# A change to a kernel

A Trainium2 kernel in Tile. Each change is traced through the code before it is run; then its result is given, and at the end why.

## The inputs

From the reference program:

~~~python
D_MODEL = 1024
BATCH = 1
SEQ = 512
DEPTH = 2
MLA_HEADS = 8
MLA_NOPE_DIM = 128
MLA_ROPE_DIM = 64
MLA_V_DIM = 128
MLA_Q_RANK = 384
MLA_KV_RANK = 256
ROPE_THETA = 10000.0
SWA_Q_HEADS = 16
SWA_KV_HEADS = 4
SWA_HEAD_DIM = 64
WINDOW = 128
REL_BUCKETS = 32
REL_MAX_DIST = 128
D_FF = 4 * D_MODEL
BLOCK = 128
LN_EPS = 1e-5
RMS_EPS = 1e-6
kernel_name = 'yoco_mla_swa_sink_t5_deepnorm'
_drawn_inputs = setup_inputs
def setup_inputs(seed: int = 0) -> dict:
    key = jax.random.key(seed)
    ks = jax.random.split(key, 20)
    n_a = DEPTH // 2
    n_b = DEPTH - n_a
    beta = (8 * DEPTH) ** -0.25
    f32 = jnp.float32
    def nrm(k, shape, fan_in, gain=1.0):
        return jax.random.normal(k, shape, f32) * (gain * fan_in ** -0.5)
    in_w = MLA_Q_RANK + MLA_KV_RANK + MLA_ROPE_DIM
    kv_k = nrm(ks[8], (D_MODEL, 1, SWA_KV_HEADS * SWA_HEAD_DIM), D_MODEL)
    kv_v = nrm(ks[9], (D_MODEL, 1, SWA_KV_HEADS * SWA_HEAD_DIM), D_MODEL, beta)
    return {
        'x': jax.random.normal(ks[0], (BATCH, SEQ, D_MODEL), f32),
        'mla_w_in': nrm(ks[1], (n_a, D_MODEL, in_w), D_MODEL),
        'mla_g_q': 1.0 + 0.05 * jax.random.normal(ks[2], (n_a, MLA_Q_RANK), f32),
        'mla_g_kv': 1.0 + 0.05 * jax.random.normal(ks[3], (n_a, MLA_KV_RANK), f32),
        'mla_w_uq': nrm(ks[4], (n_a, MLA_Q_RANK, MLA_HEADS, MLA_NOPE_DIM + MLA_ROPE_DIM), MLA_Q_RANK),
        'mla_w_uk': nrm(ks[5], (n_a, MLA_KV_RANK, MLA_HEADS, MLA_NOPE_DIM), MLA_KV_RANK),
        'mla_w_uv': nrm(ks[6], (n_a, MLA_KV_RANK, MLA_HEADS, MLA_V_DIM), MLA_KV_RANK, beta),
        'mla_w_o': nrm(ks[7], (n_a, MLA_HEADS * MLA_V_DIM, D_MODEL), MLA_HEADS * MLA_V_DIM, beta),
        'kv_w_shared': jnp.concatenate([kv_k, kv_v], axis=1).reshape(D_MODEL, 2 * SWA_KV_HEADS * SWA_HEAD_DIM),
        'swa_w_q': nrm(ks[10], (n_b, D_MODEL, SWA_Q_HEADS * SWA_HEAD_DIM), D_MODEL),
        'swa_sinks': 0.5 * jax.random.normal(ks[11], (n_b, SWA_Q_HEADS), f32),
        'swa_w_o': nrm(ks[12], (n_b, SWA_Q_HEADS * SWA_HEAD_DIM, D_MODEL), SWA_Q_HEADS * SWA_HEAD_DIM, beta),
        'rel_bias': 0.5 * jax.random.normal(ks[13], (REL_BUCKETS, SWA_Q_HEADS), f32),
        'mlp_w_up': nrm(ks[14], (DEPTH, D_MODEL, D_FF), D_MODEL),
        'mlp_w_down': nrm(ks[15], (DEPTH, D_FF, D_MODEL), D_FF, beta),
        'ln_mix_g': 1.0 + 0.05 * jax.random.normal(ks[16], (DEPTH, D_MODEL), f32),
        'ln_mix_b': 0.02 * jax.random.normal(ks[17], (DEPTH, D_MODEL), f32),
        'ln_mlp_g': 1.0 + 0.05 * jax.random.normal(ks[18], (DEPTH, D_MODEL), f32),
        'ln_mlp_b': 0.02 * jax.random.normal(ks[19], (DEPTH, D_MODEL), f32),
    }
def setup_inputs(seed=0):
    import zlib
    import numpy as np
    out = dict(_drawn_inputs(seed))
    spreads = {}
    factors = {'mla_g_q': 8.0, 'mla_g_kv': 8.0, 'mla_w_uk': 2.722, 'swa_sinks': 22.926, 'rel_bias': 4.223}
    for name, (base, spread) in spreads.items():
        noise = np.random.default_rng([zlib.crc32(name.encode()), seed]).standard_normal(out[name].shape)
        drawn = base * np.exp(spread * noise) if base else spread * noise
        out[name] = __import__('jax').numpy.asarray(drawn.astype(out[name].dtype))
    for name, factor in factors.items():
        out[name] = (out[name] * factor).astype(out[name].dtype)
    return out
~~~

## The kernel

This version passes the check below. Parts that the changes do not touch are left out, as marked.

~~~python
import math
from contextlib import ExitStack
import numpy as np
import concourse.bass as bass
from concourse import mybir
F32 = mybir.dt.float32
F32R = mybir.dt.float32r
AF = mybir.ActivationFunctionType
ALU = mybir.AluOpType
PSUM = bass.MemoryType.PSUM
DRAM = bass.MemoryType.DRAM
P = 128
D = 1024
S = 512
NT = S // P
KD = D // P
QR, KVR = 384, 256
H = 8
NOPE, ROPE = 128, 64
FF = 4096
NFF = 4
SQH, SKVH, SHD = 16, 4, 64
GRP = SQH // SKVH
ALPHA = math.sqrt(2.0)
MLA_SCALE = (NOPE + ROPE) ** -0.5
SWA_SCALE = SHD ** -0.5
NEG = -3.0e38
LN_EPS, RMS_EPS = 1e-5, 1e-6
BANDW = 384
POOL_O, POOL_SO = (0, 2), (0, 1, 2)
# ... lines 31 to 37 stand in the diff
def build(tc, nc, io, out):
    with ExitStack() as top:
        cp = top.enter_context(tc.tile_pool(name="cp", bufs=1))
        wp = top.enter_context(tc.tile_pool(name="wp", bufs=1))
        xp = top.enter_context(tc.tile_pool(name="xp", bufs=1))
        sp = top.enter_context(tc.tile_pool(name="sp", bufs=1))
        ps = top.enter_context(tc.tile_pool(name="ps", bufs=1, space=PSUM))
        dr = top.enter_context(tc.tile_pool(name="dr", bufs=1, space=DRAM))
        n_names = [0]
        lo, hi = slice(0, 64), slice(64, 128)
        def nm(s):
            n_names[0] += 1
            return f"{s}_{n_names[0]}"
        def bank(cols=512, tag="mm", bufs=6):
            return ps.tile([P, cols], F32, tag=tag, bufs=bufs, name=nm(tag), padded_shape=[P, 512])
        def tbank():
            return bank(512, "tr", 2)
        def f32(ap):
            return ap.bitcast(F32)
        def split(dst_h, dst_l, src, engine=None, keep=False):
            high = nc.scalar.activation(dst_h, src, AF.Copy)
            if keep:
                pe(high)
            low = (engine or nc.vector).tensor_sub(dst_l, src, f32(dst_h))
            if pinned[0] and engine in (None, nc.vector):
                pe(low)
            return high, low
        def behind(pair):
            both = ExitStack()
            for ins in pair or ():
# ... lines 68 to 71 left out
        pinned = [False]
        def pin(ins):
            if pinned[0]:
                pe(ins)
        def group(dst, pairs, first=True, last=True, **kw):
            for i, (st, mv) in enumerate(pairs):
                pe(nc.tensor.matmul(
                    dst, st, mv, start=first and i == 0, stop=last and i == len(pairs) - 1, **kw
                ))
        def three(sh, sl, mh, ml):
            return [(sh, mh), (sh, ml), (sl, mh)]
        stream, off_ring = [], []
        fetchers, at_hand, fetched = {}, {}, set()
        def tiles_of_weights(aside=None):
            if aside:
                return aside()
            wh = wp.tile([P, 1024], F32R, tag="wh", bufs=4, name=nm("wh"))
            wl = wp.tile([P, 1024], F32R, tag="wl", bufs=4, name=nm("wl"))
            return wh, wl
        def raw_tile():
            return wp.tile([P, 1024], F32, tag="raw", bufs=2, name=nm("raw"))
        def queue(name, ap, low=nc.vector):
            index = len(stream)
            def make(pieces=1, between=None):
                cols = ap.shape[-1]
                raw = at_hand.pop(index) if index in at_hand else raw_tile()
                wh, wl = tiles_of_weights()
                for j in range(pieces):
                    c = slice(j * cols // pieces, (j + 1) * cols // pieces)
                    if between:
                        between(j)
                    if index not in fetched:
                        pe(nc.sync.dma_start(raw[:, c], ap[:, c]))
                    split(wh[:, c], wl[:, c], raw[:, c], low)
                return wh, wl
            def fetch(raw):
                at_hand[index] = raw
                fetched.add(index)
                pe(nc.sync.dma_start(raw[:, : ap.shape[-1]], ap))
            fetchers[index] = fetch
            stream.append((name, make))
            off_ring.append(False)
        def aside_of(i):
            mp = mlp_pool[0]
            if i == 3:
                return [mp.tile([P, 1024], F32R, tag=tag, bufs=1, name=nm("w_" + tag)) for tag in ("a11", "a21")]
            tag, bufs = (("fac", 3), ("quada", 1), ("quadb", 1))[i]
# ... lines 119 to 125 stand in the diff
                    if (key, a) == ("U", "a"):
                        quads[a] = xp.tile([P, 4, 512], F32, tag="xt", bufs=8, name=nm("wq"))
                    elif (key, a) == ("U", "b"):
                        quads[a] = xtok.tile([P, 4, 512], F32, tag="gb", bufs=1, name=nm("wq"))
                    else:
                        quads[a] = mlp_pool[0].tile([P, 4, 512], F32, tag="quad" + a, bufs=1, name=nm("wq"))
                return quads[a][:, 2 * jp : 2 * jp + 2, :]
            def flat(ap):
# ... lines 134 to 141 stand in the diff
            def loaded(a, jp, at, *more, aside=None):
                pe(nc.sync.dma_start(half(a, jp), chunk(*at, jp)))
                return grown(a, jp, *more, aside=aside)
            def alone(jp, aside=None):
                raw = raw_tile()
                pe(nc.sync.dma_start(raw.rearrange("p (a b) -> p a b", a=2), chunk(1, 0, jp)))
                wh, wl = tiles_of_weights(aside)
                split(wh, wl, raw)
                return wh, wl
            of = {
# ... lines 152 to 158 stand in the diff
            }
            def add(n, asides=(None, None)):
                for jp, aside in enumerate(asides):
                    make = (lambda jp=jp, aside=aside: of[n](jp, aside)) if aside else (lambda jp=jp: of[n](jp))
                    stream.append((name, make))
                    off_ring.append(aside is not None)
            return add
        def steps_of():
            rows = [(-1, FIRST_STEPS)] + [(q, STEPS) for q in range(NFF - 2)] + [(NFF - 2, LAST_STEPS)]
            for q, row in rows:
                for x in row.split():
                    yield x[0], q + ("'" in x), int(x[-1])
        for kp in range(4):
            queue("w_kv", io["w_kv"][kp])
        for kp in range(4):
            queue("w_q", io["w_q"][kp])
        queue("w_uv", io["w_uv"][0])
        queue("w_h", io["w_h"][0])
        queue("w_qr", io["w_qr"][0], nc.gpsimd)
        queue("w_qr", io["w_qr"][1][:, 0:512], nc.gpsimd)
        for h in range(1, H):
            if h == 4:
                queue("w_uv", io["w_uv"][1])
            queue("w_h", io["w_h"][h], nc.gpsimd)
        for c in range(8):
            queue("w_o", io["w_o"][c], nc.gpsimd if c in POOL_O else nc.vector)
        holds = []
        def mlp_stream(l):
            holds.append(len(stream) + 1)
            def up(q):
                return lambda r, c, jp: io["up"][
                    l, q * 8 + 4 * c + 2 * jp : q * 8 + 4 * c + 2 * jp + 2, :, r * 512 : (r + 1) * 512
                ].rearrange("c p x -> p c x")
            def down(q):
                return lambda r, c, jp: io["down"][l, q * 8 + 4 * c + 2 * (1 - r) + jp].rearrange(
# ... lines 194 to 207 stand in the diff
        first_sq = len(stream)
        for m in range(8):
            queue("w_sq", io["w_sq"][m], nc.gpsimd if m else nc.vector)
            if m == 0:
                for half_ in range(2):
                    queue("w_v", io["w_v"][half_])
        for c in range(8):
            queue("w_so", io["w_so"][c], nc.gpsimd if c in POOL_SO else nc.vector)
        mlp_stream(1)
        ready = {}
        state = {"next": 0, "at": 0, "hold": 0}
        AHEAD = 4
        def prep(i, *pieces):
            name, make = stream[i]
            ready[i] = (name, *make(*pieces))
        def prepare(n):
            state["hold"] += n
            while state["next"] < state["hold"]:
                prep(state["next"])
                state["next"] += 1
        def weights(name):
            i = state["at"]
            state["at"] += 1
            while state["next"] < len(stream):
                on_ring = len([j for j in range(i, state["next"] + 1) if not off_ring[j]])
                if on_ring > AHEAD or state["next"] >= state["hold"] or (off_ring[state["next"]] and mlp_pool[0] is None):
                    break
                prep(state["next"])
                state["next"] += 1
            got, wh, wl = ready.pop(i)
            assert got == name
            return wh, wl
        def xt_pair():
            hs = [xp.tile([P, 4, S], F32R, tag="xt", bufs=8, name=nm("xth")) for _ in range(2)]
            ls = [xp.tile([P, 4, S], F32R, tag="xt", bufs=8, name=nm("xtl")) for _ in range(2)]
            return hs, ls
        class Feat:
            def __init__(self):
                self.hs, self.ls = xt_pair()
            def h(self, k, cols=slice(0, S)):
                return self.hs[k // 4][:, k % 4, cols]
            def l(self, k, cols=slice(0, S)):
                return self.ls[k // 4][:, k % 4, cols]
            def turn(self, t):
                turn_tokens(t, self)
        zeros = cp.tile([P, P + 512], F32R, name="zeros")
        nc.gpsimd.memset(f32(zeros), 0.0)
        b = bank()
        group(b, [(zeros[:, :P], zeros[:, P:])] * WARM)
        x0 = Feat()
        xraw = [xp.tile([P, 4, S], F32, tag="xt", bufs=8, name=nm("xraw")) for _ in range(2)]
        def load_x(k, n):
            at = k // 4, slice(k % 4, k % 4 + n)
            src = xraw[at[0]][:, at[1], :]
            pe(nc.sync.dma_start(src, io["xT"][:, k : k + n, :]))
            split(x0.hs[at[0]][:, at[1], :], x0.ls[at[0]][:, at[1], :], src)
        state["hold"] = len(stream)
        prep(0, 2, lambda j: load_x(j, 1))
        spare = [xp.tile([P, 2, 1024], F32, tag="xt", bufs=8, name=nm("spare")) for _ in range(2)]
# ... lines 267 to 286 left out
        half = cp.tile([P, 1], F32, name="half")
# ... lines 288 to 294 left out
        xs = [None] * NT
        def load_gb(g, b):
            gb = xtok.tile([P, 2, D], F32, tag="gb", bufs=1, name=nm("gb"))
# ... lines 298 to 300 left out
        def layer_norm(t, gb, dst):
            x = xs[t]
            mv = sp.tile([P, 2], F32, tag="mv", bufs=4, name=nm("mv"))
            pin(nc.vector.bn_aggr(mv, stats[t]))
            stats[t] = None
            v = sp.tile([P, 1], F32, tag="v", bufs=8, name=nm("v"))
            pin(nc.vector.tensor_scalar(v, mv[:, 1:2], LN_EPS, None, ALU.add))
            r = rsqrt_of(v)
            pin(nc.vector.scalar_tensor_tensor(x, x, mv[:, 0:1], gb[:, 0, :], ALU.subtract, ALU.mult))
            n = 2 if dst is None and t == NT - 1 else 1
            for i in range(n):
                c = slice(i * D // n, (i + 1) * D // n)
                pin(nc.vector.scalar_tensor_tensor(x[:, c], x[:, c], r, gb[:, 1, c], ALU.mult, ALU.add))
                if dst is None:
                    nc.sync.dma_start(out[t * P : (t + 1) * P, c], x[:, c])
        def turn_tokens(t, dst):
            tk = slice(t * P, (t + 1) * P)
            for n in range(2):
                pt = tbank().rearrange("p (a b) -> p a b", a=4)
                for a in range(4):
                    k = n * 4 + a
                    pe(nc.tensor.transpose(pt[:, a, :], xs[t][:, k * P : (k + 1) * P], ident))
                split(dst.hs[n][:, :, tk], dst.ls[n][:, :, tk], pt)
        class Pair:
            def __init__(self, hs, ls):
                self.hs, self.ls = hs, ls
            def h(self, k, cols):
                return self.hs[k // 4][:, k % 4, cols]
            def l(self, k, cols):
                return self.ls[k // 4][:, k % 4, cols]
        class TokMajor:
            def __init__(self, src, evac, name):
                self.src, self.evac, self.name = src, evac, name
                self.w, self.b, self.done = [], {}, set()
            def group(self, b, t, kp, w, cols=slice(0, 512)):
                tk = slice(t * P, (t + 1) * P)
                wh, wl = w
                for kk in range(2):
                    k, c = 2 * kp + kk, slice(kk * 512 + cols.start, kk * 512 + cols.stop)
                    group(b, three(self.src.h(k, tk), self.src.l(k, tk), wh[:, c], wl[:, c]), k == 0, k == 7)
            def part(self, t, kp):
                while len(self.w) <= kp:
                    self.w.append(weights(self.name))
                if t not in self.b:
                    self.b[t] = bank()
                self.group(self.b[t], t, kp, self.w[kp])
                self.done.add((t, kp))
                if kp == 3:
                    self.evac(t, slice(0, 512), self.b[t])
            def finish(self, gb=None, dst=None, early=None):
                for kp in range(4):
                    for t in range(NT):
                        if (t, kp) not in self.done:
                            self.part(t, kp)
                if gb is not None:
                    gb = gb()
                    ws = [weights(self.name) for _ in range(4)]
                    for t in range(NT):
                        n = 2 if dst is None and t == NT - 1 else 1
                        for i in range(n):
                            c = slice(i * 512 // n, (i + 1) * 512 // n)
# ... lines 362 to 372 stand in the diff
                            prepare(early[t])
                        pinned[0] = False
                        if dst is not None and t in (1, 2):
                            with tc.high_priority():
                                dst.turn(t - 1)
                else:
                    bs = [bank() for _ in range(NT)]
                    for kp in range(4):
                        w = weights(self.name)
                        for t in range(NT):
                            self.group(bs[t], t, kp, w)
                    for t in range(NT):
                        self.evac(t, slice(512, D), bs[t])
        def run_steps(units, ahead, scores, turn, mix, fill, per, lag, rest):
            total = sum(f[0] for f in fill)
            n, spent, at = len(units), 0.0, 0
            for u in range(-ahead, n):
# ... lines 390 to 398 left out
                turn(*units[u])
# ... lines 400 to 409 left out
        def count(t, c):
            n = 256 if t == NT - 1 else 512
            if stats[t] is None:
                stats[t] = sp.tile([P, D // n, 6], F32, tag="bn", bufs=4, name=nm("bn"), padded_shape=[P, 4, 6])
            for i in range(c.start // n, c.stop // n):
                pin(nc.vector.bn_stats(stats[t][:, i, :], xs[t][:, i * n : (i + 1) * n]))
        def add_scaled(t, c, b):
            pin(nc.vector.scalar_tensor_tensor(xs[t][:, c], xs[t][:, c], ALPHA, b, ALU.mult, ALU.add))
        def add_plain(t, c, b):
            nc.vector.tensor_add(xs[t][:, c], b, xs[t][:, c])
        def add_scaled_last(t, c, b):
            add_scaled(t, c, b)
            count(t, c)
        def add_last(t, c, b):
            add_plain(t, c, b)
            count(t, c)
        def feat_major(src, w, dst, cols=slice(0, S), ks=range(KD)):
            wh, wl = w
# ... lines 428 to 430 left out
        def begin(src, chunks):
            state["hold"] = len(stream)
            ws = [weights(name) for name, _ in chunks]
            for half_ in range(2):
                cols = slice(half_ * 256, half_ * 256 + 256)
                for i, (_, evac) in enumerate(chunks):
                    b = bank(256)
                    early = half_ == 0 and i == len(chunks) - 1
# ... lines 439 to 447 left out
        class Factors:
# ... lines 449 to 452 left out
            def sum(self, n, a11, a12, a21, a22):
                if n == 5:
                    self.a = self.scratch()
                    nc.vector.tensor_sub(self.a, a21, a22)
                    return self.a
                if n == 3:
                    nc.vector.tensor_sub(self.a, self.a, a11)
                    self.b = self.scratch()
                    nc.vector.tensor_add(self.b, a12, self.a)
                    return self.b
                if n == 7:
                    nc.vector.tensor_sub(self.b, a11, a21)
                    return self.b
                return {1: a11, 2: a12, 4: a22, 6: self.a if n == 6 else None}[n]
        class XFactors(Factors):
# ... lines 468 to 475 left out
                    self.tiles[tile] = xp.tile([P, 2, 4, 256], F32R, tag="xt", bufs=8, name=nm(("xth", "xtl")[p]))
                return self.tiles[tile][:, at[1]]
            def turn(self, t):
                half_, tk = t // 2, slice(t % 2 * P, (t % 2 + 1) * P)
                if t % 2 == 0:
                    self.xf[half_] = self.mp.tile([P, 2, 4, 256], F32R, tag="fac", bufs=3, name=nm("xf"))
                pts = []
                for n in range(2):
                    pt = tbank().rearrange("p (a b) -> p a b", a=4)
                    pts.append(pt)
                    for a in range(4):
                        k = n * 4 + a
                        pe(nc.tensor.transpose(pt[:, a, :], xs[t][:, k * P : (k + 1) * P], ident))
                    if half_ == 0:
                        split(self.part(n + 1, 0)[:, :, tk], self.part(n + 1, 1)[:, :, tk], pt)
                    nc.scalar.activation(f32(self.xf[half_][:, n, :, tk]), pt, AF.Copy)
                if half_ == 1:
                    if t % 2 == 0:
                        self.a = self.scratch()
                    nc.vector.tensor_sub(self.a[:, :, tk], pts[0], f32(self.xf[1][:, 1, :, tk]))
                    split(self.part(5, 0)[:, :, tk], self.part(5, 1)[:, :, tk], self.a[:, :, tk], keep=True)
                if t == NT - 1:
                    state["hold"] = len(stream)
                    quarters = [f32(self.xf[i][:, n]) for i in range(2) for n in range(2)]
                    first = split(self.part(3, 0), self.part(3, 1), self.sum(3, *quarters))
                    with behind(first):
                        for n in (6, 7, 4):
                            split(self.part(n, 0), self.part(n, 1), self.sum(n, *quarters))
                    state["first"] = first
        def mlp(src, gb, dst, mp):
            u2 = [mp.tile([P, 512], F32, name=nm("u2")) for _ in range(2)]
            lows, highs = slice(0, 512), slice(512, D)
            own_bank = {1: 1, 2: 1, 5: 5, 7: 7, 4: 7, 6: 6}
            def take(t, c, b):
                nc.vector.tensor_sub(xs[t][:, c], xs[t][:, c], b)
            class Block:
                def __init__(self, q):
# ... lines 513 to 515 left out
                    self.down = Factors(mp)
                    self.fac = {}
                def bank(self, key, i):
                    if (key, i) not in self.banks:
                        self.banks[key, i] = tbank() if key == ("U", 6) else bank()
                    return self.banks[key, i]
# ... lines 522 to 525 left out
                def up(self, n):
                    w = [weights("up") for _ in range(2)]
                    key = {3: 3}.get(n) or own_bank[n]
                    for j in range(4):
                        b = self.bank(("U", key), j // 2)
                        wh, wl = w[j // 2]
                        for k in range(4):
                            c = slice(j % 2 * 512 + k * P, j % 2 * 512 + (k + 1) * P)
                            group(
                                b[:, j % 2 * 256 : j % 2 * 256 + 256],
                                three(wh[:, c], wl[:, c], src.part(n, 0)[:, k, :], src.part(n, 1)[:, k, :]),
                                n not in (2, 4) and k == 0 and j % 2 == 0, k == 3, skip_group_check=True,
# ... lines 538 to 540 left out
                        if (self.q, j) == (0, 1) and n in (1, 2):
                            with tc.high_priority():
                                src.turn(n + 1)
                def up_out(self, n, i):
                    pairs = slice(2 * i, 2 * i + 2)
                    of = lambda key: self.banks[("U", key), i].rearrange("p (a b) -> p a b", a=2)
                    done = None
                    if n == 1:
                        if i == 0:
                            self.u = self.down.scratch()
                        nc.scalar.activation(self.u[:, pairs], of(1), AF.Copy)
                    elif n == 2:
                        nc.scalar.activation(self.quarter("a12")[:, pairs], of(1), AF.Relu)
                        if i == 1:
                            nc.scalar.activation(self.g["a12"], self.g["a12"], AF.Square)
                    elif n == 6:
                        if i == 0:
                            self.v = self.down.scratch()
                        nc.vector.tensor_add(self.u[:, pairs], of(6), self.u[:, pairs])
                        nc.vector.tensor_sub(self.v[:, pairs], of(5), self.u[:, pairs])
                        done = "a11"
                        nc.vector.tensor_add(self.quarter(done)[:, pairs], of(3), self.v[:, pairs])
                    elif n == 7:
                        done = "a21"
                        nc.vector.tensor_sub(self.quarter(done)[:, pairs], self.v[:, pairs], of(7))
                    elif n == 4:
                        done = "a22"
                        nc.vector.tensor_add(self.quarter(done)[:, pairs], of(7), self.u[:, pairs])
# ... lines 569 to 583 stand in the diff
                    for t in range(2):
                        tk = slice(t * P, (t + 1) * P)
                        b = self.bank(("D", key), t)
                        for m in range(4):
                            wh, wl = w[m // 2]
                            c = slice(m % 2 * 512, (m % 2 + 1) * 512)
                            group(
                                b, three(f[:, 0, m, tk], f[:, 1, m, tk], wh[:, c], wl[:, c]),
                                n not in (2, 3, 4) and m == 0, m == 3, skip_group_check=True,
                            )
                        add = add_scaled if self.q == 0 else add_plain
                        if n == 1 and self.q == 0:
                            nc.vector.tensor_copy(u2[t], b)
                        elif n in (1, 6):
                            nc.vector.tensor_add(u2[t], b, u2[t])
                        elif n == 2:
                            add(t, lows, b)
                        elif n == 5:
                            add(2 + t, highs, b)
                        elif n == 3:
                            add(t, highs, b)
                        elif n == 7:
                            take(2 + t, highs, b)
                        elif n == 4:
                            add(2 + t, lows, b)
            blocks = [Block(q) for q in range(NFF)]
            steps = list(steps_of())
            at = {}
# ... lines 612 to 647 stand in the diff
            const = mp.tile([P, C_ALL], F32, name="const")
            with tc.issue_after(small.ins):
                nc.sync.dma_start(const, io["const"])
            cmask = const[:, C_MASK : C_MASK + 512]
            cos = const[:, C_COS : C_COS + 256].rearrange("p (t d) -> p t d", t=NT)
            sin = const[:, C_SIN : C_SIN + 256].rearrange("p (t d) -> p t d", t=NT)
            ckv_h = mp.tile([P, 2, S], F32R, name="ckv_h")
            ckv_l = mp.tile([P, 2, S], F32R, name="ckv_l")
            khh = mp.tile([P, S], F32R, name="khh")
            kll = mp.tile([P, S], F32R, name="kll")
            cq_h = mp.tile([P, 3, S], F32R, name="cq_h")
            cq_l = mp.tile([P, 3, S], F32R, name="cq_l")
            qrot = mp.tile([P, NT, 512], F32, name="qrot")
            def scratch():
                return mp.tile([P, 512], F32, tag="p", bufs=4, name=nm("p"))
            def normed(b, n):
# ... lines 664 to 667 left out
                nc.vector.tensor_scalar(v, ss, 1.0 / n, RMS_EPS, ALU.mult, ALU.add)
# ... lines 669 to 681 left out
            def rope(dst, src, t, n, other):
                s = src.rearrange("p (h d) -> p h d", h=n)
                d = dst.rearrange("p (h d) -> p h d", h=n)
# ... lines 685 to 690 left out
                nc.vector.tensor_add(dst, dst, other)
# ... lines 692 to 700 left out
            kvb = [bank(320) for _ in range(NT)]
            for kp in range(4):
                wh, wl = weights("w_kv")
                for t in range(NT):
                    tk = slice(t * P, (t + 1) * P)
# ... lines 706 to 727 left out
            def query_latent(t, ks):
                tk = slice(t * P, (t + 1) * P)
                for k in ks:
                    wh, wl = ws[k // 2]
# ... lines 732 to 756 left out
            def values_in():
                v_h.append(xp.tile([P, NT, S], F32R, tag="xt", bufs=8, name=nm("vh")))
                v_l.append(xp.tile([P, NT, S], F32R, tag="xt", bufs=8, name=nm("vl")))
            def values(w, t):
                wh, wl = w
                tk = slice(t * P, (t + 1) * P)
# ... lines 763 to 778 left out
            def head_queries(h):
                wh, wl = heads[h]["w"]
# ... lines 781 to 806 left out
            for t in range(NT):
                tk = slice(t * P, (t + 1) * P)
                b = bank()
                for r in range(3):
                    wh, wl = ws[r // 2]
# ... lines 812 to 815 left out
            oh = [xp.tile([P, 4, S], F32R, tag="xt", bufs=8, name=nm("oh")) for _ in range(2)]
            ol = [xp.tile([P, 4, S], F32R, tag="xt", bufs=8, name=nm("ol")) for _ in range(2)]
# ... lines 818 to 846 left out
            def turn(h, i):
                a = heads[h]
                if i == 0:
                    a["pt"] = [
                        mp.tile([P, NT, S], F32R, tag=f"pt{part}", bufs=2, name=nm("pt")) for part in range(2)
                    ]
                p = a["p", i]
                pt = tbank()
                for kb in range(i + 1):
                    pe(nc.tensor.transpose(pt[:, kb * P : (kb + 1) * P], p[:, kb * P : (kb + 1) * P], ident))
                c = slice(i * P, (i + 1) * P)
                pth, ptl = a["pt"]
                split(
                    pth[:, : i + 1, c], ptl[:, : i + 1, c], pt[:, : (i + 1) * P].rearrange("p (a b) -> p a b", b=P)
                )
# ... lines 862 to 896 left out
        xtok = top.enter_context(tc.tile_pool(name="xtok", bufs=1))
        for t in range(NT):
            xs[t] = xtok.tile([P, D], F32, tag="x", bufs=NT, name=nm("x"))
            pe(nc.sync.dma_start(xs[t], io["x"][t * P : (t + 1) * P, :]))
        gb = lambda: load_gb(io["ln_mix_g"][0], io["ln_mix_b"][0])
        x2 = Feat()
        with tc.tile_pool(name="mlp0", bufs=1) as mp:
# ... lines 904 to 909 left out
        with tc.tile_pool(name="swa", bufs=1) as mp:
# ... lines 911 to 920 left out
            def values(t):
                if t == 0:
                    wv.extend(weights("w_v") for _ in range(2))
                tk = slice(t * P, (t + 1) * P)
                b = bank(256)
                for k in range(KD):
                    wh, wl = wv[k // 4]
# ... lines 928 to 930 left out
            oh = [xp.tile([P, 4, S], F32R, tag="xt", bufs=8, name=nm("oh")) for _ in range(2)]
            ol = [xp.tile([P, 4, S], F32R, tag="xt", bufs=8, name=nm("ol")) for _ in range(2)]
# ... lines 933 to 996 left out
            def turn(h, _):
                p = ps_of[h]
                pth = mp.tile([P, NT, 256], F32R, tag="pth", bufs=2, name=nm("pth"))
                ptl = mp.tile([P, NT, 256], F32R, tag="ptl", bufs=2, name=nm("ptl"))
                for k2 in range(2):
                    pt = tbank().rearrange("p (a b) -> p a b", a=2)
                    for a in range(2):
                        kb = 2 * k2 + a
                        pe(nc.tensor.transpose(pt[:, a, 0:P], p[:, kb, P:256], ident))
                        if kb + 1 < NT:
                            pe(nc.tensor.transpose(pt[:, a, P:256], p[:, kb + 1, 0:P], ident))
                    if k2 == 0:
                        split(pth[:, 0:2, :], ptl[:, 0:2, :], pt)
                    else:
                        flat = lambda z: z.rearrange("p a b -> p (a b)")
                        c = slice(512, 512 + 384)
                        split(flat(pth)[:, c], flat(ptl)[:, c], flat(pt)[:, 0:384])
                pts[h] = pth, ptl
            ob = [None] * 8
            def mix(h):
# ... lines 1017 to 1029 left out
                low = mp.tile([64, S], F32, tag="low", bufs=2, name=nm("low"))
# ... lines 1031 to 1054 left out
        gb = lambda: load_gb(io["ln_mix_g"][1], io["ln_mix_b"][1])
        with tc.tile_pool(name="mlp1", bufs=1) as mp:
# ... lines 1057 to 1061 left out
def _const_block():
# ... lines 1063 to 1065 left out
    half = ROPE // 2
# ... lines 1067 to 1097 left out
def kernel(**inputs):
# ... lines 1099 to 1112 left out
    up, down = a["mlp_w_up"], a["mlp_w_down"]
# ... lines 1114 to 1146 left out
    arrays, io = {}, {}
    for name, v in host.items():
        v = np.ascontiguousarray(v)
        arrays[f"in_{name}"] = v
        io[name] = nc.dram_tensor(f"in_{name}", v.shape, F32, kind="ExternalInput").ap()
# ... lines 1152 to 1156 left out
~~~

## The check

Each version is built for the chip and then run in the instruction-level simulator with its race detector on. The run must end, and the outputs must be finite and agree with the reference within bounds. A version can fail by a data race, a semaphore race, a deadlock, NaN or inf, wrong values, a read of memory that it has not written, or a refusal by the build. The simulator fills memory that was never written with NaN and refuses most reads of bytes that still belong to an earlier tile. Tile gives a tile its slot at its first write; tiles of one tag take their slots in the order in which the code first writes them, while other ready work may be reordered; a deadlock over slots is found when the kernel is built.

## Change 1, to the kernel above

~~~diff
--- before.py
+++ after.py
@@ -31,7 +31,7 @@
 WARM = 10
 ON_POOL = ("w_h", "w_o", "w_sq", "w_so")
 STEPS = "U'1 D5 U'2 D3 U'5 D6 D7 U'3 D4 U'6 U'7 U'4 D'1 D'2"
-FIRST_STEPS, LAST_STEPS = "U'1 U'2 U'5 U'3 U'6 U'7 U'4 D'1 D'2", "U'1 D5 U'2 D3 U'5 D6 D7 U'3 U'6 U'7 U'4 D4"
+FIRST_STEPS, LAST_STEPS = "U'1 U'2 U'5 U'3 U'6 U'7 U'4 D'1 D'2", STEPS + " D'5 D'3 D'6 D'7 D'4"
 AHEAD_S, AHEAD_B = 3, 2
 C_MASK, C_COS, C_SIN = 0, 512, 768
 C_ALL = 1024
@@ -119,7 +119,7 @@
             pair = mp.tile([P, 2, 1024], F32R, tag=tag, bufs=bufs, name=nm("w_" + tag))
             return pair[:, 0], pair[:, 1]
         mlp_pool = [None]
-        def queue_seven(name, key, chunk):
+        def queue_seven(name, key, chunk, last=False):
             quads = {}
             def half(a, jp):
                 if a not in quads:
@@ -134,8 +134,9 @@
                 return ap.rearrange("p a b -> p (a b)")
             def grown(a, jp, *more, aside=None):
                 wh, wl = tiles_of_weights(aside)
+                low = nc.gpsimd if last and jp else nc.vector
                 with behind(state.pop("first", None) if (key, a, jp) == ("U", "b", 1) else None):
-                    split(wh, wl, flat(half(a, jp)), keep=(a, bool(more)) == ("b", True) and key == "U")
+                    split(wh, wl, flat(half(a, jp)), low, keep=(a, bool(more)) == ("b", True) and key == "U")
                 if more:
                     nc.gpsimd.dma_start(half(a, jp), chunk(*more, jp), accum_op=ALU.add)
                 return wh, wl
@@ -152,7 +153,7 @@
                 1: lambda jp, aside=None: loaded("a", jp, (0, 0), 0, 1, aside=aside),
                 5: lambda jp: grown("a", jp, 1, 1),
                 6: lambda jp: grown("a", jp, 1, 0),
-                4: lambda jp: grown("a", jp),
+                4: lambda jp, aside=None: grown("a", jp, aside=aside),
                 2: alone,
                 3: lambda jp: loaded("b", jp, (1, 1), 0, 1),
                 7: lambda jp: grown("b", jp),
@@ -194,14 +195,17 @@
                     "p (a b) -> p a b", a=2
                 )
             add = {("U", q): queue_seven("up", "U", up(q)) for q in range(NFF)}
-            add |= {("D", q): queue_seven("down", "D", down(q)) for q in range(NFF - 1)}
+            add |= {("D", q): queue_seven("down", "D", down(q), q == NFF - 1) for q in range(NFF)}
+            def spare_pair():
+                pair = xp.tile([P, 2, 1024], F32R, tag="xt", bufs=8, name=nm("w_xt"))
+                return pair[:, 0], pair[:, 1]
             for i, (which, q, n) in enumerate(steps_of()):
                 if i < 2:
                     add[which, q](n, [lambda j=2 * i + jp: aside_of(j) for jp in range(2)])
+                elif (which, q, n) == ("D", NFF - 1, 4):
+                    add[which, q](n, [spare_pair] * 2)
                 else:
                     add[which, q](n)
-            for c in range(8):
-                queue("down", io["down"][l, (NFF - 1) * 8 + c])
         mlp_stream(0)
         for m in range(2):
             queue("w_k", io["w_k"][m])
@@ -362,11 +366,11 @@
                             b = bank(512 // n)
                             for kp in range(4):
                                 self.group(b, t, kp, ws[kp], c)
-                            pinned[0] = early
+                            pinned[0] = False
                             with tc.high_priority():
                                 self.evac(t, slice(512 + c.start, 512 + c.stop), b)
                             pinned[0] = False
-                        pinned[0] = early
+                        pinned[0] = False
                         with tc.high_priority():
                             layer_norm(t, gb, dst)
                         if early:
@@ -569,15 +573,66 @@
                     if done and i == 1:
                         nc.scalar.activation(self.g[done], self.g[done], AF.Relu)
                         nc.scalar.activation(self.g[done], self.g[done], AF.Square)
-                def factor(self, n, quad=False):
-                    if quad:
-                        f = mp.tile([P, 2, 4, 256], F32R, tag="quada", bufs=1, name=nm("fac"))
-                    else:
-                        f = mp.tile([P, 2, 4, 256], F32R, tag="fac", bufs=3, name=nm("fac"))
+                def factor(self, n):
+                    f = mp.tile([P, 2, 4, 256], F32R, tag="fac", bufs=3, name=nm("fac"))
                     g = [self.g.get(a) for a in ("a11", "a12", "a21", "a22")]
-                    split(f[:, 0], f[:, 1], g[2] if n == 0 else self.down.sum(n, *g))
+                    split(f[:, 0], f[:, 1], self.down.sum(n, *g))
                     self.fac[n] = f
+                def products(self, n, f, w, t, b, cols=slice(0, 512), first=True):
+                    tk = slice(t * P, (t + 1) * P)
+                    for m in range(4):
+                        wh, wl = w[m // 2]
+                        c = slice(m % 2 * 512 + cols.start, m % 2 * 512 + cols.stop)
+                        group(
+                            b, three(f[:, 0, m, tk], f[:, 1, m, tk], wh[:, c], wl[:, c]),
+                            first and m == 0, m == 3, skip_group_check=True,
+                        )
+                def down_last(self, n):
+                    if n == 7:
+                        for t in range(2):
+                            self.last_pair(t)
+                        return
+                    w = [weights("down") for _ in range(2)]
+                    f = self.fac.pop(n)
+                    key = {3: 5}.get(n) or own_bank[n]
+                    for t in range(2):
+                        b = self.bank(("D", key), t)
+                        self.products(n, f, w, t, b, first=n not in (2, 3))
+                        if n == 1:
+                            nc.vector.tensor_add(u2[t], b, u2[t])
+                            nc.gpsimd.tensor_sub(xs[2 + t][:, highs], xs[2 + t][:, highs], u2[t])
+                            nc.gpsimd.tensor_sub(xs[t][:, highs], xs[t][:, highs], u2[t])
+                            nc.gpsimd.tensor_add(xs[2 + t][:, lows], xs[2 + t][:, lows], u2[t])
+                        elif n == 2:
+                            add_last(t, lows, b)
+                        elif n == 5:
+                            add_plain(2 + t, highs, b)
+                        elif n == 3:
+                            add_plain(t, highs, b)
+                        elif n == 6:
+                            whole(t, lambda: (take(t, highs, b), count(t, highs)))
+                            take(2 + t, highs, b)
+                            add_plain(2 + t, lows, b)
+                def last_pair(self, t):
+                    if t == 0:
+                        self.w74 = [[weights("down") for _ in range(2)] for _ in range(2)]
+                    b = bank()
+                    self.products(7, self.fac[7], self.w74[0], t, b)
+                    take(2 + t, highs, b)
+                    count(2 + t, highs)
+                    add_plain(2 + t, lows, b)
+                    n = 2 if dst is None and t == 1 else 1
+                    for i in range(n):
+                        c = slice(i * 512 // n, (i + 1) * 512 // n)
+                        b = bank(512 // n)
+                        self.products(4, self.fac[4], self.w74[1], t, b, c)
+                        if i < n - 1:
+                            add_last(2 + t, c, b)
+                    whole(2 + t, lambda: add_last(2 + t, c, b))
                 def down_(self, n):
+                    if self.q == NFF - 1:
+                        self.down_last(n)
+                        return
                     w = [weights("down") for _ in range(2)]
                     f = self.fac.pop(n)
                     key = {3: 5}.get(n) or own_bank[n]
@@ -612,36 +667,32 @@
             for i, (which, q, n) in enumerate(steps):
                 if which == "D":
                     i_q = steps.index(("U", q, {1: 6, 2: 2}.get(n, 4)))
-                    i_last = steps.index(("U", q + 1, {2: 2, 3: 2}.get(n, 6))) - 1
+                    i_last = len(steps) if q == NFF - 1 else steps.index(("U", q + 1, {2: 2, 3: 2}.get(n, 6))) - 1
                     at.setdefault(max(min(i - 2, i_last), i_q), []).append((q, n))
+            early = dst and (0, 0, 0, 1)
+            gbs = []
+            def whole(t, evac):
+                if not gbs:
+                    gbs.append(gb())
+                pinned[0] = False
+                with tc.high_priority():
+                    evac()
+                    layer_norm(t, gbs[0], dst)
+                if early:
+                    prepare(early[t])
+                pinned[0] = False
+                if dst is not None and t in (1, 2):
+                    with tc.high_priority():
+                        dst.turn(t - 1)
             for i, (which, q, n) in enumerate(steps):
+                if (which, q, n) == ("D", NFF - 1, 7) and dst is not None:
+                    state["hold"] = first_sq
                 if which == "U":
                     blocks[q].up(n)
-                else:
+                elif (q, n) != (NFF - 1, 4):
                     blocks[q].down_(n)
-                    if (q, n) == (NFF - 2, 6):
-                        for t in range(2):
-                            take(t, highs, u2[t])
-                            take(2 + t, highs, u2[t])
-                            add_plain(2 + t, lows, u2[t])
                 for q_, n_ in sorted(at.get(i, ()), key=lambda x: [y[2] for y in steps if y[0] == "D" and y[1] == x[0]].index(x[1])):
                     blocks[q_].factor(n_)
-            b = blocks[NFF - 1]
-            b.factor(2)
-            b.factor(1)
-            b.factor(4)
-            b.factor(0, True)
-            class Hidden:
-                def h(self, k, cols):
-                    return self.of(0, k, cols)
-                def l(self, k, cols):
-                    return self.of(1, k, cols)
-                def of(self, p, k, cols):
-                    n = ((2, 1), (4, 0))[cols.start // 256][k // 4]
-                    return b.fac[n][:, p, k % 4, cols.start % 256 : cols.start % 256 + P]
-            if dst is not None:
-                state["hold"] = first_sq
-            TokMajor(Hidden(), add_last, "down").finish(gb, dst, dst and (0, 0, 0, 1))
         ed = dr.tile([SQH, BANDW], F32, name="ed")
         band = dr.tile([SQH, P, 256], F32, name="band")
         with tc.tile_pool(name="mla", bufs=1) as mp:
~~~

### Trace

1. The hunks, in order.
- `LAST_STEPS` becomes `STEPS + " D'5 D'3 D'6 D'7 D'4"`, so block 3's down product also takes seven products.
- `queue_seven` gains `last`. `grown` sends the low half of the split to `nc.gpsimd` when `last and jp`. `of[4]` accepts `aside`.
- `add` covers D for q = 3. `spare_pair` (tag `xt`, 8 slots) holds the weights of D'4. The eight plain `down` chunks go.
- `finish`: `pinned[0] = early` becomes `False`.
- `factor` loses `quad`. `products`, `down_last` and `last_pair` are new (PSUM tag `mm`, `u2`, `xs`, `stats`).
- The `mlp` loop gains `whole` (layer norm, `prepare`, `dst.turn`), and `state["hold"] = first_sq` moves to step D'7. `Hidden` and the `TokMajor` finish go.

2. Steps. The last row has q = 2, so `'` gives block 3, and the tail is U'4 (index k), D'1, D'2, D'5, D'3, D'6, D'7, D'4 at k+1..k+7. Each name exists in `add`, and `steps.index(("U", q + 1, ...))` is skipped for q = 3. No lookup fails.

3. Are the weights laid out for seven products? The old finish read chunk `(NFF - 1) * 8 + c` with kp 0,1 against fac 2 or 4 (a12, a22) and kp 2,3 against a11 or a21. `down(q)` reads `4 * c + 2 * (1 - r) + jp`: r = 0 gives kp 2,3 and r = 1 gives kp 0,1. The layouts agree.

4. Algebra, with a, b, c, d for a11, a12, a21, a22. Weights: P1 W00, P5 W00+W01, P6 W00+W01+W11, P4 all four, P3 W11, P7 W11+W01, P2 W10. New evacuation: token tiles t, highs get P5+P3−P1−P6 = aW01 + bW11. Tiles 2+t, highs get P5−P7−P1−P6 = cW01 + dW11. Tiles 2+t, lows get P7+P4+P1+P6 = cW00 + dW10. Tiles t, lows get P1+P2. `u2` holds the earlier blocks' P1+P6 when `n == 1` adds block 3's P1; P6 of block 3 is applied directly at `n == 6`. The values are right.

5. Factors. Placement `max(min(i - 2, i_last), i_q)` gives factor 1 at k−1, 2 at k, 5 at k+1, 3 at k+2, 6 at k+3, 7 at k+4, 4 at k+5. Sum 6 reads `self.a` after sum 3 has altered it, as required. At most three `fac` tiles are live (5, 3, 6 before D'5 and D'3 release theirs in turn); at k+5, factors 7 and 4 are live before D'7. Tag `fac` has three slots, so this holds.

6. PSUM. D'2 accumulates on D'1's bank key 1 and D'3 on key 5, with `first=False`, as before. In `last_pair` the 7 and 4 products have separate banks and both start with first. Lambdas run inside `whole` at once, so the rebinding of `b` and `c` does no harm. GpSimd touches only `xs`, `u2` and weight tiles, all SBUF; the Trainium skill's PSUM page bars it from PSUM, and no new GpSimd operand is there.

7. Layer norm inputs. For t in 0,1 the lows are counted at D'2 and the highs at D'6. For 2+t the highs are counted at D'7 and the lows at D'4. Both halves are written before `bn_aggr`, and no later step adds to `xs[0]` or `xs[1]`.

8. Weight preparation. During D'6's first `weights`, on-ring entries D'6a, D'6b, D'7a, D'7b make 4, which is not above `AHEAD`; D'4a and D'4b are off the ring and also get prepared, into two `xt` slots. On the second call `w_k` 0 is prepared. So `next` stands at `w_k` 1, index `first_sq - 1`.

9. What does `prepare` do in the new place? `whole` runs `if early: prepare(early[t])` after the layer norm, where `early = dst and (0, 0, 0, 1)`. `prepare(n)` does `state["hold"] += n` and then `while state["next"] < state["hold"]: prep(state["next"])`, with no `AHEAD` limit. The value of `hold` therefore decides. In the first MLP, `src.turn(n + 1)` at block 0 reaches `turn(3)`, which sets `state["hold"] = len(stream)`. The printed line that lowers it is `state["hold"] = first_sq`, formerly executed before `finish`, hence before every `prepare` there.

10. Now that line runs only at `(which, q, n) == ("D", NFF - 1, 7)`, index k+6. The first `whole` runs in D'6, at k+5: `whole(t, lambda: (take(t, highs, b), count(t, highs)))`. So `whole(0)` calls `prepare(0)` with `hold = len(stream)`. Could a left-out line have lowered it between? The small gaps (513-515, 522-525, 538-540) are in `Block`; nothing printed points to that, and a hold already at `first_sq` would make the moved line needless.

11. Following it: the while loop prepares `w_k` 1, the eight `w_sq`, two `w_v`, eight `w_so`, and the entire second MLP stream, all in code before D'7. `next` becomes `len(stream)`.
- The `wh` and `wl` tags have 4 slots, taken in code order, and each slot frees only when its matmuls have run.
- Tag `gb` has one slot. `load_gb` of the first MLP takes it, then the second MLP's four U "b" quads, all first written in code ahead of `load_gb(io["ln_mix_g"][1], ...)`.
- That later `gb` load needs the U "b" quads released; the quads are released by splits whose `wh` and `wl` slots wait for second-MLP matmuls; those matmuls need tokens normalised with that `gb`. The cycle closes on every schedule.
- The second MLP's `aside_of` tiles and D quads are also drawn from `mlp_pool[0]`, still the first MLP's pool, although their matmuls come after that pool has closed.

12. Remaining places. `pinned` False only drops `pe` calls whose body is left out; data dependencies remain tracked. `hold = first_sq` at D'7 comes too late to undo `next`.

13. Forecast. The arithmetic, banks and factor slots close. The certain fault is the call of `prepare(0)` at D'6 while `hold` still covers the whole stream: tiles of one tag are claimed ahead of tiles their release depends on. That is a slot deadlock found at the build.

Verdict before the run: it deadlocks (chance of passing: 8 in 100).

### Result

The version deadlocked.

~~~text
DeadlockException: Deadlock detected!
Tile wh_834_5044 (needed by I-5047, InstActivation from kernel.py::58) is waiting for a slot of tag 'wh' of pool 'wp' (bufs=4); all of that tag's slots are held by wh_815_4961, wh_818_4995, wh_823_5006, wh_831_5038.
Tile raw_839_5055 (needed by I-5058, InstDMACopy from kernel.py::104) is waiting for a slot of tag 'raw' of pool 'wp' (bufs=2); all of that tag's slots are held by raw_833_5043, raw_836_5049.
If the tiles on a line above must be live at the same time, raise bufs= for their tag or give some of them another tag.
  line 1204, in kernel: with _tile.TileContext(nc, schedule_with_timeline_sim=True) as tc:
~~~

## Trying a fix

Step 10 found it: `prepare(0)` runs in D'6 with `hold` still `len(stream)`. By name counts, `wh_834` is `w_sq` 0; its slots' holders 815, 818, 823, 831 are D'7a, D'7b and both `w_k`. Lowering `hold` at D'6 precedes every `whole`.

~~~diff
--- before.py
+++ after.py
@@ -686,5 +686,5 @@
                         dst.turn(t - 1)
             for i, (which, q, n) in enumerate(steps):
-                if (which, q, n) == ("D", NFF - 1, 7) and dst is not None:
+                if (which, q, n) == ("D", NFF - 1, 6) and dst is not None:
                     state["hold"] = first_sq
                 if which == "U":
~~~

With `hold` at `first_sq` before D'6, `whole(0)` prepares only `w_k` 1, whose `wh` slot D'6b frees; `w_sq` 0 follows in `whole(3)`, after D'7. Neither second-MLP asides nor quads are claimed early. In `xt`, two spare pairs and four destination tiles need six of eight slots. The dropped pins rest on left-out lines and could still hide an ordering fault, but the counts favour passing. Chance of passing: 85 in 100.

The patched version passed the check.

The run confirms that lowering `hold` one step earlier ends the deadlock, with `pinned[0] = False` left in place. It does not show which edge held D'7's matmuls, and it was not run on a chip. The patch cures the fault for the check and gives up no part of the change; no second place shows. In the forecast, "after D'7" is loose in fact: `whole(3)` runs inside that step, at the end of `last_pair(1)`. The forecast's four destination tiles in `xt` rest on the call of `mlp`, which is among the left-out lines.

## Why change 1 failed

The rule, from the code and the message: four `wh` slots cannot serve an unlimited preparation run ahead of its consumers when the release of those slots depends on tiles that the code claims behind it. `prepare` heeds only `hold`, so even `prepare(0)` runs up to it; the limit must be right before the first such call. In the original kernel `state["hold"] = first_sq` stood before `finish`, and with it before every `prepare` there.

On a chip. The build stops while the instructions are being ordered, so no program exists and nothing reaches a chip.

The trace in hindsight. Steps 9 and 10 decided it, and both hold.

Step 5 overcounts, though its conclusion about the three slots holds, in "At most three `fac` tiles are live (5, 3, 6": `fac.pop` in D'5 precedes `factor(6)` at the end of that step, so in code order at most two are live.

Step 11's `gb` cycle is not what the message shows: it names `wh` and `raw`. Whether the `gb` cycle would close was not run.

Step 12 rested on `pe`, whose body is left out. The patched version passed with the pins still dropped, so for the check they were not the fault.

The tiles drawn early from the first MLP's pool stem from the same unlimited loop, and the patched version no longer prepares those entries there.

To carry over. When a call that drains a prefetch queue up to a limit comes earlier, or the line that sets the limit comes later, check what the limit holds at the first call, since an increment of 0 may still run the whole loop past the slots of the tag.
